# A change to a kernel

A Trainium2 kernel in Tile. Each change is traced through the code before it is run; then its result is given, and at the end why.

## The inputs

From the reference program:

~~~python
D_MODEL = 1024
BATCH = 1
SEQ = 128
DEPTH = 2
DEC_BATCH = 1
DEC_SEQ = 512
PAST_LEN = 128
GRID_W = 64
N_SSD_LAYERS = (DEPTH + 1) // 2
N_FNET_LAYERS = DEPTH // 2
SSD_HEAD_DIM = 64
SSD_HEADS = D_MODEL // SSD_HEAD_DIM
D_SSD = SSD_HEADS * SSD_HEAD_DIM
SSD_STATE = 128
SSD_GROUPS = 4
SSD_CONV = 5
SSD_CHUNK = 128
CONF_CH = D_MODEL
CONF_KERNEL = 31
FNET_GROUPS = 8
D_FF = ((8 * D_MODEL // 3 + 127) // 128) * 128
FFN_CONV = 3
N_MOD = 6
EPS = 1e-6
D_XBC = D_SSD + 2 * SSD_GROUPS * SSD_STATE
D_IN = D_SSD + D_XBC + 2 * SSD_HEADS + 2 * CONF_CH
DT_MIN = 1e-3
DT_MAX = 1e-1
kernel_name = "hybrid_ssd_conformer_fnet_prefix_step"
~~~

The reference program's inputs, by name, type and shape:

~~~text
x_prompt: float32 [1, 128, 1024]
x_sample: float32 [1, 512, 1024]
c: float32 [1, 1024]
state_ssd: float32 [1, 1, 2, 16, 64, 128]
c_ctx: float32 [1024]
w_mod: float32 [2, 1024, 6144]
b_mod: float32 [2, 6144]
g_mix: float32 [2, 1024]
g_ffn: float32 [2, 1024]
w_in: float32 [1, 1024, 5152]
ssd_conv_w: float32 [1, 5, 2048]
ssd_conv_b: float32 [1, 2048]
ssd_dt_bias: float32 [1, 2, 16]
ssd_a_log: float32 [1, 2, 16]
ssd_d: float32 [1, 16]
ssd_norm: float32 [1, 1024]
conf_conv_w: float32 [1, 31, 1024]
conf_conv_b: float32 [1, 1024]
conf_ln_g: float32 [1, 1024]
conf_ln_b: float32 [1, 1024]
w_out: float32 [1, 2048, 1024]
fnet_w: float32 [1, 1024, 1024]
fnet_b: float32 [1, 1024]
ffn_w_up: float32 [2, 1024, 5632]
ffn_conv_w: float32 [2, 3, 3, 5632]
ffn_w_down: float32 [2, 2816, 1024]
norm_f: float32 [1024]
~~~

## The kernel

This version passes the check below.

~~~python
from contextlib import ExitStack
import numpy as np
import concourse.bass as bass
import concourse.tile as tile
from concourse import mybir
F32 = mybir.dt.float32
F32R = mybir.dt.float32r
I32 = mybir.dt.int32
AF = mybir.ActivationFunctionType
ALU = mybir.AluOpType
MULT, ADD, SUB, MIN, MAX = ALU.mult, ALU.add, ALU.subtract, ALU.min, ALU.max
P = 128
D = 1024
KD = D // P
NP_, NS = 128, 512
T = NP_ + NS
D_FF = 2816
NFF = D_FF // P
GRID_W = 64
ROWS = NS // GRID_W
EPS = 1e-6
CK = 31
LOW = 2000
DTAT = 1
ZMID = 0
CPAIRS = ((0,), (1, 2), (3, 4), (5, 6), (7,))
DTAT2 = 4
SCPE = (0,)
MODAT = (13, 14, 15, 16)
LN0 = 16
UP = (18, 18, 19, 19)
CROW = 15
VMODS = {17: 2, 18: 2, 19: 2}
YMODS = (4, 4, 2, 0, 0, 0, 0, 0)
MRAW = 3
BDOWN = (2,) * 8
BUP = {1: 2, 3: 2, 5: 2, 9: 2, 15: 2}
FB = 9
FIRST = (0, NFF, 1)
CHUNKS = ((6, 0), (7, 2), (5, 2), (4, 4))
ZFIRST = 0
ZLEAD = 1
PAD = CK // 2
UW = PAD + NP_ + PAD + NS
OW = UW - PAD
SB = NP_ + PAD
COLS = ((0, NP_, 0), (NP_, NS, 1))
BASE = 192
ALL = (0, 1, T)
SEGS = ((0, 1, 320), (320, 1, 320))
RUNS = ((0, 3, P), (P, 2, P))
def size(s):
    return s[1] * s[2]
def flat(ap, s):
    return ap if s[1] == 1 else ap.rearrange("p (r w) -> p r w", w=s[2])
def tok(ap, s):
    t0, n, w = s
    return ap[:, t0:t0 + w] if n == 1 else ap[:, 0:T].rearrange("p (r w) -> p r w", w=w)[:, t0 // w::2, :]
def part(ps, s, off=0, sub=None):
    o = (512 if s[0] else 512 - size(s) if s != ALL else BASE) + off
    sub = sub or s
    return flat(ps[:, o:o + size(sub)], sub)
def pieces(s):
    t0, n, w = s
    if n > 1:
        return [((0, 1, w), 0, 0), ((2 * w, n - 1, w), w, 1)] if t0 == 0 else [(s, 0, 1)]
    out = []
    for c0, cn, j in COLS:
        lo, hi = max(t0, c0), min(t0 + w, c0 + cn)
        if lo < hi:
            out.append(((lo, 1, hi - lo), lo - t0, j))
    return out
_VEC = [
    ("g_mix", 2 * 8), ("g_ffn", 2 * 8), ("conf_ln_g", 8), ("ssd_norm", 8), ("norm_f", 8),
    ("b_mod", 2 * 48), ("ssd_conv_w", 5 * 16), ("ssd_conv_b", 16),
    ("conf_conv_w", CK * 8), ("conf_conv_b", 8), ("conf_ln_b", 8), ("fnet_b", 8),
]
NGAIN = 56
VOFF = {}
_o = 0
for _n, _c in _VEC:
    VOFF[_n] = _o
    _o += _c
NV = _o
def build(nc, A, O, dbg=None):
    with tile.TileContext(nc) as tc, ExitStack() as st:
        _body(nc, tc, st, A, O, dbg or {})
def _body(nc, tc, st, A, O, dbg):
    PS = bass.MemoryType.PSUM
    one = st.enter_context(tc.tile_pool(name="one", bufs=1))
    wp = st.enter_context(tc.tile_pool(name="wp", bufs=3))
    big = st.enter_context(tc.tile_pool(name="big", bufs=3))
    sm = st.enter_context(tc.tile_pool(name="sm", bufs=2))
    psa = st.enter_context(tc.tile_pool(name="psa", bufs=3, space=PS))
    psm_ = tc.tile_pool(name="psm", bufs=2, space=PS)
    psm = psm_.__enter__()
    dr = st.enter_context(tc.tile_pool(name="dr", bufs=1, space=bass.MemoryType.DRAM))
    V, S, G, PE = nc.vector, nc.scalar, nc.gpsimd, nc.tensor
    state = {"n": 0, "pool": None}
    def acc():
        state["n"] += 1
        pool, tag = (state["pool"], "accm") if state["pool"] and state["n"] % 4 == 0 else (psa, "acc")
        return pool.tile([P, 1024], F32, tag=tag, name=tag)
    def misc():
        return acc()[:, 0:512] if state["pool"] else psm.tile([P, 512], F32, tag="misc", name="misc")
    cond = one.tile([P, KD, 2], F32, name="cond")
    S.dma_start(cond, A["cond"])
    vec = one.tile([P, NV], F32, name="vec")
    S.dma_start(vec, A["vec"])
    con = one.tile([P, 3 * P], F32, name="con")
    S.dma_start(con, A["consts"])
    ident = con[:, 0:P]
    masks = con[:, P:3 * P].rearrange("p (d q) -> p d q", d=2)
    V.tensor_scalar_mul(vec[:, 0:NGAIN], vec[:, 0:NGAIN], -0.5 / D)
    def vc(name, i):
        return vec[:, VOFF[name] + i:VOFF[name] + i + 1]
    def vs(name, i, n):
        return vec[:, VOFF[name] + i:VOFF[name] + i + n]
    ones = one.tile([P, P], F32, name="ones")
    V.memset(ones, 1.0)
    eps = one.tile([P, 1], F32, name="eps")
    V.memset(eps, EPS)
    def big_tile(dt, name):
        return big.tile([P, KD, T], dt, tag="big", name=name)
    def mark(name):
        if "_mark" in dbg:
            dbg["_mark"](name, nc.get_next_instruction_name())
    def dump(name, ap):
        if name in dbg:
            nc.sync.dma_start(dbg[name], ap)
    def weights(src, m, k0=0, nk=KD):
        raw = wp.tile([P, nk, P], F32, tag="raw", name="raw", bufs=5)
        nc.sync.dma_start(raw, src[m][:, k0:k0 + nk, :])
        return split(raw)
    def split(raw, pool=wp, tags=("wh", "wl"), bufs=3):
        shape = list(raw.shape)
        wh = pool.tile(shape, F32R, tag=tags[0], name="wh", bufs=bufs)
        S.copy(wh, raw)
        wl = pool.tile(shape, F32R, tag=tags[1], name="wl", bufs=bufs)
        G.tensor_tensor(wl, raw, wh.bitcast(F32), op=SUB)
        return wh, wl
    def mtile_k(ps, w, act, k, n, segs=SEGS):
        (wh, wl), (ah, al) = w, act
        for p, (wt, at) in enumerate(((wh, ah), (wh, al), (wl, ah))):
            for s in segs:
                PE.matmul(part(ps, s), lhsT=wt[:, k, :], rhs=tok(at, s), start=(k == 0 and p == 0), stop=(k == n - 1 and p == 2))
    def mtile(ps, w, acts, segs=SEGS):
        for k, act in enumerate(acts):
            mtile_k(ps, w, act, k, len(acts), segs)
    def acts_of(h, l, ks=range(KD)):
        return [(h[:, k, 0:T], l[:, k, 0:T]) for k in ks]
    sc_ = one.tile([P, KD, 2], F32, name="sc_")
    S.activation(sc_, cond, AF.Silu)
    modc = [one.tile([P, 48, 2], F32, name=f"modc{l}") for l in range(2)]
    modA = [[one.tile([P, KD, 2], F32, name=f"A{l}{w}") for w in range(2)] for l in range(2)]
    def mod_tensor(pool, l, w):
        raw = pool.tile([P, KD, P], F32, tag="raw", name="mraw", bufs=MRAW if pool is not wp else 5)
        nc.sync.dma_start(raw, A["w_mod"][l][w])
        ps = misc()
        for k in range(KD):
            PE.matmul(ps[0:2, 0:P], lhsT=sc_[:, k, :], rhs=raw[:, k, :], start=(k == 0), stop=(k == KD - 1))
        mr = sm.tile([P, 384], F32, tag="sqt", name="mrow", bufs=3)[0:2, 0:P]
        S.copy(mr, ps[0:2, 0:P])
        def columns():
            pt = misc()
            PE.transpose(pt[:, 0:2], mr, ident[0:2, 0:2])
            V.tensor_scalar(modc[l][:, w, :], pt[:, 0:2], vc("b_mod", 48 * l + w), None, op0=ADD)
        return columns
    def cond_rows(pool, **kw):
        rows = [pool.tile([P, D], F32, name=f"crow{j}", **kw) for j in range(2)]
        for j in range(2):
            nc.sync.dma_start(rows[j], A["condr"][j:j + 1, :].broadcast_to([P, D]))
        return rows
    def mod_vector(raw, junk, crow, l, i):
        nc.sync.dma_start(raw, A["w_modT"][l][P * i:P * i + P, :])
        n = D // junk.shape[-1]
        m = sm.tile([P, 4], F32, tag="mm", name="mm")
        for j in range(2):
            for o in range(n):
                cs_ = slice(D // n * o, D // n * (o + 1))
                V.scalar_tensor_tensor(junk, in0=raw[:, cs_], scalar=1.0, in1=crow[j][:, cs_], op0=MULT, op1=MULT,
                                       accum_out=m[:, 2 * o + j:2 * o + j + 1])
        b = vc("b_mod", 48 * l + i)
        if n == 1:
            V.tensor_scalar(modc[l][:, i, :], m[:, 0:2], b, None, op0=ADD)
        else:
            V.scalar_tensor_tensor(modc[l][:, i, :], in0=m[:, 0:2], scalar=b, in1=m[:, 2:4], op0=ADD, op1=ADD)
    def mod_scale(l, which, gname, ks=slice(0, KD)):
        a = modA[l][which]
        k0, n = ks.start, ks.stop - ks.start
        V.scalar_tensor_tensor(a[:, ks, :], in0=modc[l][:, 24 * which + 8 + k0:24 * which + 8 + k0 + n, :], scalar=1.0,
                               in1=vs(gname, 8 * l + k0, n)[:, :, None].broadcast_to([P, n, 2]), op0=ADD, op1=MULT)
        return a
    def rsqrt_table(after):
        t = sm.tile([P, 1], F32, tag="gb", name="tab")
        S.activation(t, after, AF.Abs_reciprocal_sqrt, scale=0.0, bias=eps)
    def rstd(ps, out):
        n = out.shape[-1]
        y = sm.tile([P, 384], F32, tag="sqt", name="ry", bufs=3)[:, 0:n]
        S.activation(y, ps, AF.Abs_reciprocal_sqrt, scale=1.0 / D, bias=eps)
        V.tensor_tensor(out, y, y, op=MULT)
        V.scalar_tensor_tensor(out, in0=ps, scalar=D * EPS, in1=out, op0=ADD, op1=MULT)
        V.scalar_tensor_tensor(out, in0=out, scalar=-3.0 * D, in1=y, op0=ADD, op1=MULT)
    def square_tile(s):
        return flat(sm.tile([P, 384], F32, tag="sqt", name="sqt", bufs=3)[:, 0:size(s)], s)
    class SumSq:
        def __init__(self, bc=None):
            self.a = sm.tile([P, T], F32, tag="ssq", name="ssq", bufs=1)
            self.last = {}
            self.bc = bc or sm.tile([P, T], F32, tag="yss", name="bc", bufs=1)
        def add(self, x_ap, k, s):
            if k == 0:
                t = tok(self.a, s)
            else:
                t = square_tile(s)
            S.activation(t, tok(x_ap, s), AF.Square)
            if k == KD - 1:
                self.last[s] = t
            elif k:
                V.tensor_tensor(tok(self.a, s), tok(self.a, s), t, op=ADD)
        def finish(self, s, o):
            ps = misc()[:, 0:size(s)]
            for i, a in enumerate((tok(self.a, s), self.last[s])):
                PE.matmul(flat(ps, s), lhsT=ones, rhs=a, start=(i == 0), stop=(i == 1))
            bc = self.bc[:, o:o + size(s)]
            rstd(ps, bc)
            return bc
    def modulated(t, x, bc, a, k, s):
        for sub, o, j in pieces(s):
            V.scalar_tensor_tensor(tok(t, sub), in0=tok(x[:, k, :], sub), scalar=a[:, k, j:j + 1],
                                   in1=flat(bc[:, o:o + size(sub)], sub), op0=MULT, op1=MULT)
    def norm_split(x, bc, a, sh, k, xh, xl, s):
        t = sm.tile([P, T], F32, tag="hmt", name="hmt", bufs=2)
        modulated(t, x, bc, a, k, s)
        for sub, o, j in pieces(s):
            S.activation(tok(xh[:, k, :], sub), tok(t, sub), AF.Identity, bias=sh[:, k, j:j + 1])
            V.scalar_tensor_tensor(tok(xl[:, k, :], sub), in0=tok(t, sub), scalar=sh[:, k, j:j + 1],
                                   in1=tok(xh[:, k, :], sub).bitcast(F32), op0=ADD, op1=SUB)
    def residual(x, m, ps, gt, s):
        for sub, o, j in pieces(s):
            last = V.scalar_tensor_tensor(tok(x[:, m, :], sub), in0=part(ps, s, o, sub), scalar=gt[:, m, j:j + 1],
                                          in1=tok(x[:, m, :], sub), op0=MULT, op1=ADD)
        return last
    def product(src, k0, acts, segs, after, tiles=range(KD)):
        for m in tiles:
            ps = acc()
            mtile(ps, weights(src, m, k0, len(acts)), acts, segs)
            after(m, ps)
    def ffn_norm(l, x):
        a2, sh2 = mod_scale(l, 1, "g_ffn"), modc[l][:, 24:32, :]
        xh, xl = big_tile(F32R, "xh"), big_tile(F32R, "xl")
        def then(bc, s):
            mark(f"ffnorm{l}")
            for k in range(KD):
                norm_split(x, bc, a2, sh2, k, xh, xl, s)
        return xh, xl, then
    def by_segment(src, k0, acts, x, gt, segs, then):
        ss = SumSq()
        for i, s in enumerate(segs):
            def after(m, ps):
                residual(x, m, ps, gt, s)
                ss.add(x[:, m, :], m, s)
                if m == 0:
                    rsqrt_table(x[:, m, s[0]:s[0] + 1])
            product(src, k0, acts, (s,), after)
            then(ss.finish(s, i * size(segs[0])), s)
    def transition(src, k0, acts, x, gt, then):
        n = len(acts) // 2
        product(src, k0, acts[:n], SEGS, lambda m, ps: residual(x, m, ps, gt, ALL))
        by_segment(src, k0 + n, acts[n:], x, gt, SEGS, then)
    mark("startup")
    w_in = A["w_in"]
    xin = big_tile(F32, "xin")
    xh, xl = big_tile(F32R, "xh"), big_tile(F32R, "xl")
    acts = acts_of(xh, xl)
    sh, a1 = modc[0][:, 0:8, :], modA[0][0]
    with tc.tile_pool(name="sp", bufs=1) as sp:
        for k in range(0, KD, 2):
            nc.sync.dma_start(xin[:, k:k + 2, 0:T], A["xT"][:, k:k + 2, :])
        crow = cond_rows(sp)
        rsqrt_table(eps)
        junk = sp.tile([P, D], F32, name="junk0")
        ss = SumSq()
        for k in range(KD):
            for s in SEGS:
                ss.add(xin[:, k, :], k, s)
        bc0 = ss.bc
        for s in SEGS:
            ss.finish(s, s[0])
        for t in crow:
            S.activation(t, t, AF.Silu)
        def first_weights(src, m):
            raw = wp.tile([P, KD, src.shape[-1]], F32, tag="raw", name="raw", bufs=5)
            nc.sync.dma_start(raw, src[m])
            return split(raw, sp, (f"fh{m}", f"fl{m}"), 1)
        mods = {}
        def mod_start(k):
            if k < KD:
                mods[k] = [mod_tensor(sp, 0, w) for w in ((k, 8 + k) if k in SCPE else (k,))]
                if k not in SCPE:
                    raw = sp.tile([P, D], F32, tag="rawv", name="rawv", bufs=MRAW)
                    mod_vector(raw, junk, crow, 0, 8 + k)
        def norm_tile(k):
            if k < KD:
                for f in mods[k]:
                    f()
                mod_scale(0, 0, "g_mix", slice(k, k + 1))
                norm_split(xin, bc0, a1, sh, k, xh, xl, ALL)
        mod_start(0)
        mod_start(1)
        norm_tile(0)
        first = [(acc()[0:32, :], first_weights(A["w_dt"], 0)), (acc(), first_weights(w_in, 32)), (acc(), weights(w_in, 24))]
        for k in range(KD):
            mod_start(k + 2)
            norm_tile(k + 1)
            for ps, w in first:
                mtile_k(ps, w, acts[k], k, KD)
        pd, pg0, pa0 = (ps for ps, _ in first)
    dump("xh", xh.bitcast(F32)[:, :, 0:T])
    mx = tc.tile_pool(name="mx", bufs=1)
    mxp = mx.__enter__()
    def t640(name):
        return mxp.tile([P, T], F32, tag="t640", name=name, bufs=5)
    mark("dt")
    rows = mxp.tile([P, 80], F32, name="rows")
    S.dma_start(rows, A["rows"].broadcast_to([P, 80]))
    dtb, alog, dsk = rows[:, 0:32], rows[:, 32:64], rows[:, 64:80]
    def h640(name):
        return sm.tile([P, T], F32, tag="hmt", name=name, bufs=2)
    def s160(name):
        return mxp.tile([P, 5, 32], F32, name=name)
    dtr = h640("dtr")
    S.copy(dtr[0:32, :], pd[0:32, BASE:BASE + T])
    dt, la, acs, eacs, dte, cdec = (s160(n) for n in ("dt", "la", "acs", "eacs", "dte", "cdec"))
    nega = mxp.tile([P, 32], F32, name="nega")
    acsd = dr.tile([2, 32, T], F32, name="acsd")
    def time_steps():
        mark("dt")
        pt = misc()
        for c in range(5):
            PE.transpose(pt[:, 32 * c:32 * c + 32], dtr[0:32, P * c:P * c + P], ident[0:32, 0:32])
        dtmp = [h640("dtmp0"), h640("dtmp1")]
        x_, e_, den, r_, r2, pol = (dtmp[i // 4][:, 160 * (i % 4):160 * (i % 4) + 160].rearrange("p (c w) -> p c w", c=5) for i in range(6))
        for c in range(5):
            V.tensor_tensor(x_[:, c, :].rearrange("p (g d h) -> p g d h", g=4, d=2),
                            pt[:, 32 * c:32 * c + 32].rearrange("p (d g h) -> p g d h", d=2, g=4),
                            dtb.rearrange("p (g d h) -> p g d h", g=4, d=2), op=ADD)
        S.activation(e_, x_, AF.Abs)
        S.activation(e_, e_, AF.Exp, scale=-1.0)
        S.activation(nega, alog, AF.Exp)
        V.tensor_scalar_add(den, e_, 2.0)
        V.reciprocal(den, den)
        V.tensor_tensor(r_, e_, den, op=MULT)
        V.tensor_tensor(r2, r_, r_, op=MULT)
        V.tensor_scalar(pol, r2, 2.0 / 17, 2.0 / 15, op0=MULT, op1=ADD)
        for n in (13, 11, 9, 7, 5, 3, 1):
            V.tensor_tensor(pol, pol, r2, op=MULT)
            V.tensor_scalar_add(pol, pol, 2.0 / n)
        V.tensor_tensor(pol, pol, r_, op=MULT)
        V.scalar_tensor_tensor(dt, in0=x_, scalar=0.0, in1=pol, op0=MAX, op1=ADD)
        V.scalar_tensor_tensor(la, in0=dt, scalar=-1.0, in1=nega[:, None, :].broadcast_to([P, 5, 32]), op0=MULT, op1=MULT)
        dump("dt", dt)
    def time_steps2():
        mark("dt")
        lav = la.rearrange("p c (g d h) -> p c g d h", g=4, d=2)
        pc = misc()
        for d in range(2):
            PE.matmul(pc[:, 80 * d:80 * d + 80], lhsT=masks[:, d, :], rhs=lav[:, :, :, d, :], start=True, stop=True)
        PE.matmul(pc[:, 160:320], lhsT=ones, rhs=la.rearrange("p c w -> p (c w)"), start=True, stop=True)
        for d in range(2):
            V.tensor_copy(acs.rearrange("p c (g d h) -> p c g d h", g=4, d=2)[:, :, :, d, :],
                          pc[:, 80 * d:80 * d + 80].rearrange("p (c g h) -> p c g h", c=5, g=4))
        S.activation(eacs, acs, AF.Exp)
        S.activation(cdec, pc[:, 160:320].rearrange("p (c w) -> p c w", c=5), AF.Exp)
        V.tensor_tensor(dte, pc[:, 160:320].rearrange("p (c w) -> p c w", c=5), acs, op=SUB)
        S.activation(dte, dte, AF.Exp)
        V.tensor_tensor(dte, dte, dt, op=MULT)
        for d in range(2):
            pr = acc()
            for c in range(5):
                PE.matmul(pr[0:32, P * c:P * c + P], lhsT=la[:, c, :], rhs=masks[:, d, :], start=True, stop=True)
            ar = h640("ar")
            S.copy(ar[0:32, :], pr[0:32, 0:T])
            S.dma_start(acsd[d], ar[0:32, :])
        mark("glu")
    mark("glu")
    ut = big.tile([P, KD * UW + PAD], F32, tag="bigu", name="u", bufs=1)
    u = ut[:, PAD:PAD + KD * UW].rearrange("p (k w) -> p k w", w=UW)[:, :, 0:T]
    uv = ut[:, 0:KD * UW].rearrange("p (k w) -> p k w", w=UW)
    for o in (0, PAD + NP_):
        V.memset(uv[:, :, o:o + PAD], 0.0)
    V.memset(ut[:, KD * UW:], 0.0)
    usum = sm.tile([P, T], F32, tag="ssq", name="usum", bufs=1)
    def long_conv(pair):
        o = {i: mxp.tile([P, OW], F32, tag="lc", name="lc", bufs=2) for i in pair}
        for k in range(CK - 1):
            for i in pair:
                w, x = vc("conf_conv_w", 8 * k + i), ut[:, UW * i + k:UW * i + k + OW]
                if k == 0:
                    V.tensor_scalar(o[i], x, w, vc("conf_conv_b", i), op0=MULT, op1=ADD)
                else:
                    V.scalar_tensor_tensor(o[i], in0=x, scalar=w, in1=o[i], op0=MULT, op1=ADD)
        for b0, n, _ in COLS:
            for i in pair:
                at = PAD * (1 if b0 else 0) + b0
                V.scalar_tensor_tensor(u[:, i, b0:b0 + n], in0=ut[:, UW * i + at + CK - 1:UW * i + at + CK - 1 + n],
                                       scalar=vc("conf_conv_w", 8 * (CK - 1) + i), in1=o[i][:, at:at + n], op0=MULT, op1=ADD)
    for i in range(8):
        if i == 0:
            pg, pa = pg0, pa0
        else:
            pg = acc()
            mtile(pg, weights(w_in, 32 + i), acts)
        sg = t640("sg")
        S.activation(sg, pg[:, BASE:BASE + T], AF.Sigmoid)
        if i:
            pa = acc()
            mtile(pa, weights(w_in, 24 + i), acts)
        V.tensor_tensor(uv[:, i, PAD:PAD + NP_], pa[:, BASE:BASE + NP_], sg[:, 0:NP_], op=MULT)
        V.tensor_tensor(uv[:, i, 2 * PAD + NP_:2 * PAD + T], pa[:, BASE + NP_:BASE + T], sg[:, NP_:T], op=MULT)
        if i == DTAT:
            time_steps()
        if i == DTAT2:
            time_steps2()
    mark("conv31")
    with tc.high_priority(offset=-LOW):
        for pair in CPAIRS:
            long_conv(pair)
            done = [i for p in CPAIRS[:CPAIRS.index(pair)] for i in p]
            for i in pair:
                if len(done) == 1:
                    G.tensor_tensor(usum, u[:, done[0], :], u[:, i, :], op=ADD)
                elif done and not (pair == CPAIRS[-1] and i == pair[-1]):
                    G.tensor_tensor(usum, usum, u[:, i, :], op=ADD)
                done.append(i)
    dump("u", u[:, :, 0:T])
    mark("x")
    yT = big_tile(F32, "yT")
    yss = sm.tile([P, T], F32, tag="yss", name="yss", bufs=1)
    def gate(k):
        ps = acc()
        mtile(ps, weights(w_in, k), acts)
        S.activation(yT[:, k, :], ps[:, BASE:BASE + T], AF.Silu)
    def short_conv(m, name):
        ps = acc()
        mtile(ps, weights(w_in, KD + m), acts)
        a = t640("cv" + name)
        S.activation(a, ps[:, BASE:BASE + T], AF.Identity, scale=vc("ssd_conv_w", 2 * 16 + m), bias=vc("ssd_conv_b", m))
        for j in (0, 1, 3, 4):
            d = j - 2
            for b0, n, _ in COLS:
                lo, hi = max(0, -d), n - max(0, d)
                V.scalar_tensor_tensor(a[:, b0 + lo:b0 + hi], in0=ps[:, BASE + b0 + lo + d:BASE + b0 + hi + d],
                                       scalar=vc("ssd_conv_w", j * 16 + m), in1=a[:, b0 + lo:b0 + hi], op0=MULT, op1=ADD)
        S.activation(a, a, AF.Silu)
        return a
    def bc4(ap):
        return ap[:, :, None].broadcast_to([P, ap.shape[1], 64])
    def heads(ap):
        return ap.rearrange("p (h w) -> p h w", w=64)
    def project(g, r):
        r["xs"], r["xb"] = [], []
        def x(h):
            r["xs"].append(short_conv(2 * g + h, f"x{h}"))
        def b():
            r["bt"] = short_conv(8 + g, "b")
            for c in range(5):
                ps = misc()
                for i, s in enumerate(r["xs"] + [r["bt"]]):
                    PE.transpose(ps[:, P * i:P * i + P], s[:, P * c:P * c + P], ident)
                t = mxp.tile([P, 384], F32, tag="xb", name="xb", bufs=8)
                S.copy(t, ps[:, 0:384])
                r["xb"].append(t)
        def c():
            r["ct"] = short_conv(12 + g, "c")
        return [lambda: x(0), lambda: x(1), b, c]
    def col(t, g, c, d):
        return t[:, c, 8 * g + 4 * d:8 * g + 4 * d + 4]
    def state_step(r, g, d, c, h):
        xdd = mxp.tile([P, 256], F32, tag="xdd", name="xdd", bufs=2)
        G.tensor_tensor(heads(xdd), heads(r["xb"][c][:, 0:256]), bc4(col(dte, g, c, d)), op=MULT)
        ps = misc()
        PE.matmul(ps[:, 0:256], lhsT=r["xb"][c][:, 256:384], rhs=xdd, start=True, stop=True)
        hn = mxp.tile([P, 256], F32, tag=f"hst{d}", name="hn", bufs=(2, 5)[d])
        if h is None:
            S.copy(hn, ps[:, 0:256])
            nc.sync.dma_start(O["st"][d][:, 256 * g:256 * g + 256], hn)
        else:
            hd = mxp.tile([P, 256], F32, tag="hd", name="hd", bufs=1)
            G.tensor_tensor(heads(hd), heads(h), bc4(col(cdec, g, c, d)), op=MULT)
            V.tensor_tensor(hn, ps[:, 0:256], hd, op=ADD)
        return hn
    def states(r, g):
        for d in range(2):
            state_step(r, g, d, 0, None)
        h0 = []
        for d in range(2):
            t = mxp.tile([P, 256], F32, tag=f"hst{d}", name="h0", bufs=(2, 5)[d])
            S.dma_start(t, A["h0"][d][:, 256 * g:256 * g + 256])
            h0.append(t)
        r["hf"], r["hb"] = {1: h0[0]}, {4: h0[1]}
        for c in (4, 3, 2):
            r["hb"][c - 1] = state_step(r, g, 1, c, r["hb"][c])
    def scan_load(i):
        g, c = divmod(i, 5)
        Q[i]["e"] = []
        for d in range(2):
            pool, tag, n = (sm, "hmt", 2) if i % 3 == 2 else (mxp, "e", 4)
            e = pool.tile([P, 4, P], F32, tag=tag, name="e", bufs=n)
            EQ.dma_start(e, acsd[d:d + 1, 8 * g + 4 * d:8 * g + 4 * d + 4, P * c:P * c + P].broadcast_to([P, 4, P]))
            Q[i]["e"].append(e)
    def scan_a(r, g, c, q):
        cs_ = slice(P * c, P * c + P)
        q["xd"] = []
        for d in range(2):
            e = q["e"][d]
            for h in range(4):
                i = 8 * g + 4 * d + h
                S.activation(e[:, h, :], e[:, h, :], AF.Relu, scale=-1.0, bias=acs[:, c, i:i + 1])
            S.activation(e, e, AF.Exp, scale=-1.0)
            x = mxp.tile([P, 256], F32, tag="xd", name="xd", bufs=3)
            G.tensor_tensor(heads(x), heads(r["xb"][c][:, 0:256]), bc4(col(dt, g, c, d)), op=MULT)
            q["xd"].append(x)
        y = mxp.tile([P, 256], F32, tag="y", name="y", bufs=3)
        G.tensor_tensor(heads(y), heads(r["xb"][c][:, 0:256]), bc4(dsk[:, 4 * g:4 * g + 4]), op=MULT)
        q["y"] = y
        ps = misc()
        PE.matmul(ps[:, 0:P], lhsT=r["bt"][:, cs_], rhs=r["ct"][:, cs_], start=True, stop=True)
        cm = mxp.tile([P, 2, P], F32, tag="cm", name="cm", bufs=2)
        V.tensor_tensor(cm, ps[:, None, 0:P].broadcast_to([P, 2, P]), masks, op=MULT)
        q["cm"] = cm
    def scan_b(r, g, c, q):
        cs_ = slice(P * c, P * c + P)
        for d in range(2):
            last = V.tensor_tensor(q["e"][d], q["e"][d], q["cm"][:, d:d + 1, :].broadcast_to([P, 4, P]), op=MULT)
        ps = q["ps"] = misc()
        y = q["y"]
        for h in range(4):
            hs = slice(64 * h, 64 * h + 64)
            for d in range(2):
                PE.matmul(ps[:, P + 64 * h:P + 64 * h + 64], lhsT=q["e"][d][:, h, :], rhs=q["xd"][d][:, hs], start=(d == 0), stop=(d == 1))
        if c:
            po = misc()
            for d, hp in ((0, r["hf"][c]), (1, r["hb"][c])):
                PE.matmul(po[:, 256 * d:256 * d + 256], lhsT=r["ct"][:, cs_], rhs=hp, start=True, stop=True)
            t1 = q["t1"] = mxp.tile([P, 512], F32, tag="t1", name="t1", bufs=1)
            V.tensor_tensor(heads(t1), heads(po[:, 0:512]), bc4(eacs[:, c, 8 * g:8 * g + 8]), op=MULT)
            G.tensor_tensor(y, y, t1[:, 0:256], op=ADD)
            G.tensor_tensor(y, y, t1[:, 256:512], op=ADD)
            if c < 4:
                r["hf"][c + 1] = state_step(r, g, 0, c, r["hf"][c])
        return last
    def scan_c(r, g, c, q):
        cs_ = slice(P * c, P * c + P)
        ps, y = q["ps"], q["y"]
        V.tensor_tensor(y, ps[:, P:P + 256], y, op=ADD)
        for h in range(2):
            PE.transpose(ps[:, 384 * h:384 * h + P], y[:, P * h:P * h + P], ident)
        for h in range(2):
            k = 2 * g + h
            V.tensor_tensor(yT[:, k, cs_], ps[:, 384 * h:384 * h + P], yT[:, k, cs_], op=MULT)
        if g == 3:
            ynorm(c)
        elif c == 4:
            for h in range(2):
                k = 2 * g + h
                if k == 0:
                    S.activation(yss, yT[:, k, :], AF.Square)
                else:
                    for s in SEGS:
                        t = square_tile(s)
                        S.activation(t, tok(yT[:, k, :], s), AF.Square)
                        G.tensor_tensor(tok(yss, s), tok(yss, s), t, op=ADD)
    def ynorm(c):
        mark("ynorm")
        cs_ = slice(P * c, P * c + P)
        sq = sm.tile([P, 384], F32, tag="sqt", name="ysq", bufs=3)[:, 0:2 * P]
        S.activation(sq.rearrange("p (k t) -> p k t", k=2), yT[:, 6:8, cs_], AF.Square)
        ps = misc()
        for i, a in enumerate((yss[:, cs_], sq[:, 0:P], sq[:, P:2 * P])):
            PE.matmul(ps[:, 0:P], lhsT=ones, rhs=a, start=(i == 0), stop=(i == 2))
        rstd(ps[:, 0:P], yss[:, cs_])
    for k in range(ZFIRST):
        gate(k)
    mark("proj0")
    R = [{} for _ in range(4)]
    for f in project(0, R[0]):
        f()
    for k in range(ZFIRST, ZFIRST + ZMID):
        gate(k)
    fillers = [[] for _ in range(20)]
    for k in range(ZFIRST + ZMID, KD):
        fillers[max(0, 5 * (k // 2) - ZLEAD + 2 * (k % 2))].append(lambda k=k: gate(k))
    for g in range(1, 4):
        for n, f in enumerate(project(g, R[g])):
            fillers[5 * g - 5 + n].append(f)
    todo0 = list(range(16, 48))
    def mods():
        for f in [mod_tensor(wp, 0, todo0.pop(0)) for _ in range(2)]:
            f()
    L = {}
    def ln_mean():
        mark("ln")
        ps = acc()
        for s in SEGS:
            for i, a in enumerate((usum, u[:, CPAIRS[-1][-1], :])):
                PE.matmul(part(ps, s), lhsT=ones, rhs=tok(a, s), start=(i == 0), stop=(i == 1))
        L["mu"] = ps[:, BASE:BASE + T]
        L["ss"] = SumSq(mxp.tile([P, OW], F32, tag="lc", name="lnbc", bufs=2)[:, 0:T])
    def ln_center(i):
        mark("ln")
        V.scalar_tensor_tensor(u[:, i, :], in0=L["mu"], scalar=-1.0 / D, in1=u[:, i, :], op0=MULT, op1=ADD)
        for s in SEGS:
            L["ss"].add(u[:, i, :], i, s)
    def ln_rstd():
        mark("ln")
        for s in SEGS:
            L["ss"].finish(s, s[0])
    def ln_apply(i):
        mark("ln")
        if i == 0:
            L["h"], L["l"] = big_tile(F32R, "uh"), big_tile(F32R, "ul")
        t = t640("lnt")
        V.tensor_tensor(t, u[:, i, 0:T], L["ss"].bc, op=MULT)
        S.activation(t, t, AF.Silu, scale=vc("conf_ln_g", i), bias=vc("conf_ln_b", i))
        S.copy(L["h"][:, i, :], t)
        G.tensor_tensor(L["l"][:, i, :], t, L["h"][:, i, :].bitcast(F32), op=SUB)
        if i == KD - 1:
            x = L["x"] = big.tile([P, KD, T], F32, tag="bigu", name="x", bufs=1)
            for k in range(KD):
                nc.sync.dma_start(x[:, k, 0:T], A["xT"][:, k, :])
    gt = modc[0][:, 16:24, :]
    def u_product(m):
        mark("wout")
        product(A["w_out"], KD, acts_of(L["h"], L["l"]), SEGS, lambda m, ps: residual(L["x"], m, ps, gt, ALL), (m, m + 1))
    def mod_rows():
        L["crow"] = cond_rows(wp, tag="raw", bufs=5)
        for t in L["crow"]:
            S.activation(t, t, AF.Silu)
    fillers[CROW].append(mod_rows)
    for i in MODAT:
        fillers[i].append(mods)
    fillers[LN0].append(ln_mean)
    fillers[LN0] += [lambda i=i: ln_center(i) for i in range(KD)]
    fillers[LN0 + 1].append(ln_rstd)
    fillers[LN0 + 1] += [lambda i=i: ln_apply(i) for i in range(KD)]
    for i in range(4):
        fillers[UP[i]].append(lambda i=i: u_product(2 * i))
    Q = [{} for _ in range(20)]
    EQ = nc.sync
    for i in range(-2, 21):
        mark(f"scan{i}")
        if i + 2 < 20:
            scan_load(i + 2)
        if 0 <= i + 1 < 20:
            g, c = divmod(i + 1, 5)
            if c == 0:
                states(R[g], g)
            scan_a(R[g], g, c, Q[i + 1])
        if 0 <= i < 20:
            mark(f"fill{i}")
            for f in fillers[i]:
                f()
            mark(f"scan{i}")
            g, c = divmod(i, 5)
            ins = scan_b(R[g], g, c, Q[i])
            with tc.issue_after(ins.ins):
                for _ in range(VMODS.get(i, 0)):
                    raw = wp.tile([P, D], F32, tag="raw", name="raw", bufs=5)
                    mod_vector(raw, t640("junk")[:, 0:512], L["crow"], 0, todo0.pop(0))
        if 0 <= i - 1 < 20:
            g, c = divmod(i - 1, 5)
            scan_c(R[g], g, c, Q[i - 1])
    dump("ytok", yT)
    mx.__exit__(None, None, None)
    psm_.__exit__(None, None, None)
    state["pool"] = st.enter_context(tc.tile_pool(name="psn", bufs=1, space=PS))
    yp_ = tc.tile_pool(name="yp", bufs=1)
    yp = yp_.__enter__()
    x = L["x"]
    mark("y")
    yh = yp.tile([P, KD, T], F32R, name="yh")
    yl = yp.tile([P, KD, T], F32R, name="yl")
    for k in range(KD):
        V.scalar_tensor_tensor(yT[:, k, :], in0=yT[:, k, :], scalar=vc("ssd_norm", k), in1=yss, op0=MULT, op1=MULT)
        S.copy(yh[:, k, :], yT[:, k, :])
        G.tensor_tensor(yl[:, k, :], yT[:, k, :], yh[:, k, :].bitcast(F32), op=SUB)
    dump("yh", yh.bitcast(F32)[:, :, 0:T])
    mark("wout")
    mm = yp.tile([P, 4, D], F32, name="mm0")
    def after_y(m, ps):
        with tc.issue_after(residual(x, m, ps, gt, ALL).ins):
            for _ in range(min(YMODS[m], len(todo0))):
                w = todo0.pop(0)
                mod_vector(mm[:, 1 + w % 3, :], mm[:, 0, :], L["crow"], 0, w)
    product(A["w_out"], 0, acts_of(yh, yl)[:4], SEGS, after_y)
    xh, xl, then = ffn_norm(0, x)
    by_segment(A["w_out"], 4, acts_of(yh, yl)[4:], x, gt, SEGS, then)
    dump("x1", x[:, :, 0:T])
    yp_.__exit__(None, None, None)
    def ffn(l, x, xh, xl, background, segs, then):
        mark(f"ffn{l}")
        acts = acts_of(xh, xl)
        wup, wdn = A["ffn_w_up"][l], A["ffn_w_down"][l]
        gt = modc[l][:, 40:48, :]
        with tc.tile_pool(name=f"ff{l}", bufs=1) as fp:
            cw = fp.tile([P, 9 * 44], F32, name="cw")
            S.dma_start(cw, A["ffn_conv_w"][l])
            def conv(ps, m):
                a = fp.tile([P, T], F32, tag="cv", name="cva", bufs=4)
                def w(r, c):
                    i = (3 * r + c) * 44 + m
                    return cw[:, i:i + 1]
                S.mul(a, ps[:, BASE:BASE + T], w(1, 1))
                for c in (0, 2):
                    d = c - 1
                    lo, hi = max(0, -d), NP_ - max(0, d)
                    V.scalar_tensor_tensor(a[:, lo:hi], in0=ps[:, BASE + lo + d:BASE + hi + d], scalar=w(1, c),
                                           in1=a[:, lo:hi], op0=MULT, op1=ADD)
                av = a[:, NP_:T].rearrange("p (r c) -> p r c", c=GRID_W)
                pv = ps[:, BASE + NP_:BASE + T].rearrange("p (r c) -> p r c", c=GRID_W)
                for r in range(3):
                    for c in range(3):
                        if r == 1 and c == 1:
                            continue
                        dr_, dc = r - 1, c - 1
                        r0, r1 = max(0, -dr_), ROWS - max(0, dr_)
                        c0, c1 = max(0, -dc), GRID_W - max(0, dc)
                        last = V.scalar_tensor_tensor(av[:, r0:r1, c0:c1], in0=pv[:, r0 + dr_:r1 + dr_, c0 + dc:c1 + dc],
                                               scalar=w(r, c), in1=av[:, r0:r1, c0:c1], op0=MULT, op1=ADD)
                return a, last
            ps0 = {}
            def first_up():
                w = [weights(wup, b) for b in FIRST]
                ps0.update((b, acc()) for b in FIRST)
                for k in range(KD):
                    for b, w_ in zip(FIRST, w):
                        mtile_k(ps0[b], w_, acts[k], k, KD, SEGS[:1])
                for b, w_ in zip(FIRST, w):
                    mtile(ps0[b], w_, acts, SEGS[1:])
            def up(j):
                cv = []
                for b in (j, NFF + j):
                    ps = ps0.get(b)
                    if ps is None:
                        ps = acc()
                        mtile(ps, weights(wup, b), acts)
                    c, last = conv(ps, b)
                    cv.append(c)
                S.activation(cv[1], cv[1], AF.Silu)
                G.tensor_tensor(cv[0], cv[0], cv[1], op=MULT)
                h_ = fp.tile([P, T], F32R, tag="fh", name="fh", bufs=FB)
                l_ = fp.tile([P, T], F32R, tag="fl", name="fl", bufs=FB)
                S.copy(h_, cv[0])
                G.tensor_tensor(l_, cv[0], h_.bitcast(F32), op=SUB)
                background(last, BUP.get(j, 0))
                return h_, l_
            def after(m, ps):
                background(residual(x, m, ps, gt, ALL), BDOWN[m])
            first_up()
            pend = None
            k0 = 0
            for n, at in CHUNKS:
                us = []
                for i in range(n):
                    us.append(up(k0 + i))
                    if i + 1 == at and pend:
                        product(wdn, *pend, SEGS, after)
                pend = (k0, us)
                k0 += n
            by_segment(wdn, *pend, x, gt, segs, then)
    mark("modl1")
    mm = big_tile(F32, "mm1").rearrange("p k t -> p (k t)").rearrange("p (i d) -> p i d", d=D)
    crow = [mm[:, j, :] for j in range(2)]
    for j in range(2):
        nc.sync.dma_start(crow[j], A["condr"][j:j + 1, :].broadcast_to([P, D]))
        S.activation(crow[j], crow[j], AF.Silu)
    todo = [(0, i) for i in todo0] + [(1, i) for i in range(48)]
    def background(ins, n):
        with tc.issue_after(ins.ins):
            for l, i in [todo.pop(0) for _ in range(min(n, len(todo)))]:
                mod_vector(mm[:, 3 + i % 2, :], mm[:, 2, :], crow, l, i)
    A3, sh1, gt1 = modA[1][0], modc[1][:, 0:8, :], modc[1][:, 16:24, :]
    H = NS // 2
    F = {}
    sh2x = one.tile([P, KD], F32, name="sh2x")
    def fourier_norm(bc, s):
        mark("fnorm")
        if s == RUNS[0]:
            mod_scale(1, 0, "g_mix")
            V.tensor_scalar_mul(sh2x, sh1[:, :, 1], 2.0)
            F["h"], F["l"] = big_tile(F32R, "fxh"), big_tile(F32R, "fxl")
        runs, pair = pieces(s)[:-1], pieces(s)[-1]
        (ta, n, w), o, j = pair
        for k in range(KD):
            t = sm.tile([P, T], F32, tag="hmt", name="hmt", bufs=2)
            modulated(t, x, bc, A3, k, s)
            xh, xl = F["h"][:, k, 0:T], F["l"][:, k, 0:T]
            for sub, o, j in runs:
                S.activation(tok(xh, sub), tok(t, sub), AF.Identity, bias=sh1[:, k, j:j + 1])
                V.scalar_tensor_tensor(tok(xl, sub), in0=tok(t, sub), scalar=sh1[:, k, j:j + 1],
                                       in1=tok(xh, sub).bitcast(F32), op0=ADD, op1=SUB)
            f = sm.tile([P, 384], F32, tag="sqt", name="f", bufs=3)[:, 0:2 * P].rearrange("p (s t) -> p s t", s=2)
            lo, hi = t[:, ta:ta + w], t[:, ta + 2 * w:ta + 3 * w]
            V.scalar_tensor_tensor(f[:, 0, :], in0=lo, scalar=sh2x[:, k:k + 1], in1=hi, op0=ADD, op1=ADD)
            V.tensor_tensor(f[:, 1, :], lo, hi, op=SUB)
            fh, fl = tok(xh, pair[0]), tok(xl, pair[0])
            S.copy(fh, f)
            G.tensor_tensor(fl, f, fh.bitcast(F32), op=SUB)
    ffn(0, x, xh, xl, background, RUNS, fourier_norm)
    assert not todo
    dump("x2", x[:, :, 0:T])
    mark("fnorm")
    with tc.tile_pool(name="fn", bufs=1) as fn:
        def table(name, n):
            th, tl = (fn.tile([P, n], F32R, name=name + v) for v in "hl")
            for o in range(0, n, 1024):
                cs_ = slice(o, min(n, o + 1024))
                raw = wp.tile([P, cs_.stop - o], F32, tag="raw", name=name, bufs=5)
                S.dma_start(raw, A[name][:, cs_])
                S.copy(th[:, cs_], raw)
                G.tensor_tensor(tl[:, cs_], raw, th[:, cs_].bitcast(F32), op=SUB)
            return th, tl
        d1h, d1l = table("dft1", 256)
        dsh, dsl = table("dfts", 2048)
        dp = fn.tile([P, 256], F32, name="dp")
        S.dma_start(dp, A["dftp"])
        xh, xl = F["h"], F["l"]
        mark("dft")
        gb = fn.tile([P, KD, 2], F32, name="gb")
        V.tensor_tensor(gb, gt1, vs("fnet_b", 0, KD)[:, :, None].broadcast_to([P, KD, 2]), op=MULT)
        vp = fn.tile([P, KD, 256], F32, name="vp")
        for g in range(KD):
            ps = misc()[:, 0:256]
            for p, (at, tt) in enumerate(((xh, d1h), (xl, d1h), (xh, d1l))):
                PE.matmul(ps, lhsT=at[:, g, 0:P], rhs=tt, start=(p == 0), stop=(p == 2))
            S.copy(vp[:, g, :], ps)
        fh, fl = big_tile(F32R, "fh"), fn.tile([P, KD, T], F32R, name="fl")
        tv = [t.rearrange("p (o t s k) -> p o t s k", o=2, t=2, s=2) for t in (dsh, dsl)]
        B = [{} for _ in range(KD)]
        def channels(g, half):
            if half:
                B[g]["ps"] = acc()
            ps = B[g]["ps"]
            for o in range(2):
                src = slice(P * (1 + half + 2 * o), P * (2 + half + 2 * o))
                for p, (at, tt) in enumerate(((xh, d1h), (xl, d1h), (xh, d1l))):
                    PE.matmul(ps[:, 512 * half + 256 * o:512 * half + 256 * o + 256], lhsT=at[:, g, src], rhs=tt, start=(p == 0), stop=(p == 2))
            if not half:
                vh = B[g]["h"] = wp.tile([P, 4, 256], F32R, tag="wh", name="vh", bufs=3)
                vl = B[g]["l"] = wp.tile([P, 4, 256], F32R, tag="wl", name="vl", bufs=3)
                pv = ps.rearrange("p (c n) -> p c n", n=256)
                S.copy(vh, pv)
                V.tensor_tensor(vl, pv, vh.bitcast(F32), op=SUB)
        def tokens(g):
            vh, vl = B[g]["h"], B[g]["l"]
            ps = acc()
            for s in range(2):
                PE.matmul(ps[:, 0:P], lhsT=vp[:, g, P * s:P * s + P], rhs=dp[:, P * s:P * s + P], start=(s == 0), stop=(s == 1))
            for o in range(2):
                n = 0
                for t in range(2):
                    for s in range(2):
                        for vt, tt in ((vh, tv[0]), (vl, tv[0]), (vh, tv[1])):
                            PE.matmul(ps[:, 512 + H * o:512 + H * o + H], lhsT=vt[:, 2 * t + o, P * s:P * s + P], rhs=tt[:, o, t, s, :],
                                      start=(n == 0), stop=(n == 11))
                            n += 1
            S.copy(fh[:, g, 0:NP_], ps[:, 0:P])
            V.tensor_tensor(fl[:, g, 0:NP_], ps[:, 0:P], fh[:, g, 0:NP_].bitcast(F32), op=SUB)
            po = ps[:, 512:1024].rearrange("p (o m) -> p o m", o=2)
            hv = fh[:, g, NP_:T].rearrange("p (m o) -> p o m", o=2)
            lv = fl[:, g, NP_:T].rearrange("p (m o) -> p o m", o=2)
            S.copy(hv, po)
            V.tensor_tensor(lv, po, hv.bitcast(F32), op=SUB)
        channels(0, 1)
        channels(1, 1)
        channels(0, 0)
        channels(1, 0)
        for g in range(KD):
            tokens(g)
            for c0, cn, j in COLS:
                G.tensor_scalar(x[:, g, c0:c0 + cn], x[:, g, c0:c0 + cn], gb[:, g, j:j + 1], None, op0=ADD)
            if g + 2 < KD:
                channels(g + 2, 1)
                channels(g + 2, 0)
        dump("fh", fh.bitcast(F32)[:, :, 0:T])
        mark("fnetw")
        xh, xl, then = ffn_norm(1, x)
        transition(A["fnet_w"], 0, acts_of(fh, fl), x, gt1, then)
    dump("x3", x[:, :, 0:T])
    def final(bc, s):
        mark("final")
        for k in range(KD):
            V.scalar_tensor_tensor(tok(x[:, k, :], s), in0=tok(x[:, k, :], s), scalar=vc("norm_f", k), in1=bc, op0=MULT, op1=MULT)
            nc.sync.dma_start(O["yT"][:, k, s[0]:s[0] + s[2]], tok(x[:, k, :], s))
    ffn(1, x, xh, xl, lambda *a: None, SEGS, final)
def _cols(a):
    a = np.asarray(a)
    r = a.reshape(-1, a.shape[-1] // P, P)
    return r.transpose(2, 0, 1).reshape(P, -1)
def _tiles(w):
    *n, r, c = w.shape
    w = w.reshape(*n, r // P, P, c // P, P)
    return np.moveaxis(w, (-2, -3, -4), (-4, -3, -2))
def _tables():
    i = np.arange(P)
    up = (i[:, None] <= i[None, :]).astype(np.float64)
    consts = np.concatenate([np.eye(P), up, up.T], 1)
    def cs(n, rows, cols, sign, norm):
        ang = 2 * np.pi * (np.outer(rows, cols) % n) / n
        return np.cos(ang) * norm, sign * np.sin(ang) * norm
    dft1 = np.concatenate(cs(P, i, i, 1, 1.0), 1)
    dftp = np.concatenate(cs(NP_, i, i, -1, 1 / np.sqrt(NP_ * P)), 1)
    l = np.arange(NS // 2)
    both = [np.stack(cs(NS, l, 2 * l + o, -1, 1 / np.sqrt(NS * P))) for o in range(2)]
    dfts = np.stack(both).reshape(2, 2, 2, P, NS // 2).transpose(3, 0, 2, 1, 4).reshape(P, -1)
    return {k: np.ascontiguousarray(v, dtype=np.float32) for k, v in
            (("consts", consts), ("dft1", dft1), ("dftp", dftp), ("dfts", dfts))}
def host_arrays(inputs):
    a = {k: np.asarray(v) for k, v in inputs.items()}
    x = np.concatenate([a["x_prompt"][0], a["x_sample"][0]], 0)
    out = {
        "xT": x.reshape(T, KD, P).transpose(2, 1, 0),
        "cond": np.stack([a["c_ctx"].reshape(KD, P), a["c"].reshape(KD, P)], 0).transpose(2, 1, 0),
        "h0": a["state_ssd"].reshape(2, D, P).transpose(0, 2, 1),
        "vec": np.concatenate([_cols(a[n]) for n, _ in _VEC], 1),
    }
    order = lambda t: t.reshape(2, 4, 4).transpose(1, 0, 2).reshape(32)
    out["rows"] = np.concatenate([order(a["ssd_dt_bias"][0]), order(a["ssd_a_log"][0]), a["ssd_d"][0]])[None, :]
    out["condr"] = np.concatenate([a["c_ctx"].reshape(1, D), a["c"].reshape(1, D)], 0)
    out["w_mod"] = _tiles(a["w_mod"])
    out["w_modT"] = a["w_mod"].transpose(0, 2, 1)
    out["ffn_conv_w"] = np.stack([_cols(t) for t in a["ffn_conv_w"]])
    w = a["w_in"][0]
    out["w_in"] = _tiles(np.concatenate([w[:, :3 * D], w[:, 3 * D + 32:]], 1))
    out["w_dt"] = w[:, 3 * D:3 * D + 32].reshape(1, KD, P, 32).transpose(0, 2, 1, 3)
    out["w_out"], out["fnet_w"] = _tiles(a["w_out"][0]), _tiles(a["fnet_w"][0])
    out["ffn_w_up"], out["ffn_w_down"] = _tiles(a["ffn_w_up"]), _tiles(a["ffn_w_down"])
    out.update(_tables())
    return {k: np.ascontiguousarray(v) for k, v in out.items()}
def kernel(**inputs):
    import concourse.bacc as _bacc
    from concourse.bass_utils import run_bass_kernel_spmd as _run
    nc = _bacc.Bacc("TRN2", target_bir_lowering=False, num_devices=1)
    arrays = host_arrays(inputs)
    A = {k: nc.dram_tensor("in_" + k, v.shape, F32, kind="ExternalInput").ap() for k, v in arrays.items()}
    O = {"yT": nc.dram_tensor("yT", (P, KD, T), F32, kind="ExternalOutput").ap(),
         "st": nc.dram_tensor("st", (2, P, D), F32, kind="ExternalOutput").ap()}
    build(nc, A, O)
    r = _run(nc, [{"in_" + k: v for k, v in arrays.items()}], core_ids=[0])
    y = r.results[0]["yT"].transpose(2, 1, 0).reshape(T, D)
    s = r.results[0]["st"].transpose(0, 2, 1).reshape(1, 1, 2, 16, 64, 128)
    return (np.ascontiguousarray(y[None, :NP_]), np.ascontiguousarray(y[None, NP_:]), np.ascontiguousarray(s))
~~~

## The check

Each version is built for the chip and then run in the instruction-level simulator with its race detector on. The run must end, and the outputs must be finite and agree with the reference within bounds. A version can fail by a data race, a semaphore race, a deadlock, NaN or inf, wrong values, a read of memory that it has not written, or a refusal by the build. The simulator fills memory that was never written with NaN and refuses most reads of bytes that still belong to an earlier tile. Tile gives a tile its slot at its first write; tiles of one tag take their slots in the order in which the code first writes them, while other ready work may be reordered; a deadlock over slots is found when the kernel is built.

## Change 1, to the kernel above

~~~diff
--- before.py
+++ after.py
@@ -33,8 +33,9 @@
 VMODS = {17: 2, 18: 2, 19: 2}
 YMODS = (4, 4, 2, 0, 0, 0, 0, 0)
 MRAW = 3
-BDOWN = (2,) * 8
-BUP = {1: 2, 3: 2, 5: 2, 9: 2, 15: 2}
+MODS0 = ({1: 2, 3: 2, 5: 2, 9: 2}, ((2,) * 8, (2,) * 8, (0,) * 8))
+MODS1 = ({}, ((1,) * 8, (0,) * 8, (0,) * 8))
+MODSF = (1,) * 8
 FB = 9
 FIRST = (0, NFF, 1)
 CHUNKS = ((6, 0), (7, 2), (5, 2), (4, 4))
@@ -247,10 +248,12 @@
             mtile(ps, weights(src, m, k0, len(acts)), acts, segs)
             after(m, ps)
     def ffn_norm(l, x):
-        a2, sh2 = mod_scale(l, 1, "g_ffn"), modc[l][:, 24:32, :]
+        a2, sh2 = modA[l][1], modc[l][:, 24:32, :]
         xh, xl = big_tile(F32R, "xh"), big_tile(F32R, "xl")
         def then(bc, s):
             mark(f"ffnorm{l}")
+            if s[0] == 0:
+                mod_scale(l, 1, "g_ffn")
             for k in range(KD):
                 norm_split(x, bc, a2, sh2, k, xh, xl, s)
         return xh, xl, then
@@ -264,9 +267,9 @@
                     rsqrt_table(x[:, m, s[0]:s[0] + 1])
             product(src, k0, acts, (s,), after)
             then(ss.finish(s, i * size(segs[0])), s)
-    def transition(src, k0, acts, x, gt, then):
+    def transition(src, k0, acts, x, after, gt, then):
         n = len(acts) // 2
-        product(src, k0, acts[:n], SEGS, lambda m, ps: residual(x, m, ps, gt, ALL))
+        product(src, k0, acts[:n], SEGS, after)
         by_segment(src, k0 + n, acts[n:], x, gt, SEGS, then)
     mark("startup")
     w_in = A["w_in"]
@@ -698,8 +701,10 @@
     by_segment(A["w_out"], 4, acts_of(yh, yl)[4:], x, gt, SEGS, then)
     dump("x1", x[:, :, 0:T])
     yp_.__exit__(None, None, None)
-    def ffn(l, x, xh, xl, background, segs, then):
+    def ffn(l, x, xh, xl, mods, segs, then):
         mark(f"ffn{l}")
+        background = big_background()
+        mods_up, mods_down = mods
         acts = acts_of(xh, xl)
         wup, wdn = A["ffn_w_up"][l], A["ffn_w_down"][l]
         gt = modc[l][:, 40:48, :]
@@ -753,33 +758,37 @@
                 l_ = fp.tile([P, T], F32R, tag="fl", name="fl", bufs=FB)
                 S.copy(h_, cv[0])
                 G.tensor_tensor(l_, cv[0], h_.bitcast(F32), op=SUB)
-                background(last, BUP.get(j, 0))
+                background(last, mods_up.get(j, 0))
                 return h_, l_
-            def after(m, ps):
-                background(residual(x, m, ps, gt, ALL), BDOWN[m])
+            def after(n, m, ps):
+                background(residual(x, m, ps, gt, ALL), mods_down[n][m])
             first_up()
             pend = None
             k0 = 0
-            for n, at in CHUNKS:
+            for c, (n, at) in enumerate(CHUNKS):
                 us = []
                 for i in range(n):
                     us.append(up(k0 + i))
                     if i + 1 == at and pend:
-                        product(wdn, *pend, SEGS, after)
+                        product(wdn, *pend, SEGS, lambda m, ps: after(c - 1, m, ps))
                 pend = (k0, us)
                 k0 += n
             by_segment(wdn, *pend, x, gt, segs, then)
-    mark("modl1")
-    mm = big_tile(F32, "mm1").rearrange("p k t -> p (k t)").rearrange("p (i d) -> p i d", d=D)
-    crow = [mm[:, j, :] for j in range(2)]
-    for j in range(2):
-        nc.sync.dma_start(crow[j], A["condr"][j:j + 1, :].broadcast_to([P, D]))
-        S.activation(crow[j], crow[j], AF.Silu)
     todo = [(0, i) for i in todo0] + [(1, i) for i in range(48)]
-    def background(ins, n):
-        with tc.issue_after(ins.ins):
-            for l, i in [todo.pop(0) for _ in range(min(n, len(todo)))]:
-                mod_vector(mm[:, 3 + i % 2, :], mm[:, 2, :], crow, l, i)
+    class Background:
+        def __init__(self, rows, junk, raws):
+            self.crow, self.junk, self.raws, self.n = rows, junk, raws, 0
+            for j in range(2):
+                nc.sync.dma_start(rows[j], A["condr"][j:j + 1, :].broadcast_to([P, D]))
+                S.activation(rows[j], rows[j], AF.Silu)
+        def __call__(self, ins, n):
+            with tc.issue_after(ins.ins):
+                for l, i in [todo.pop(0) for _ in range(min(n, len(todo)))]:
+                    mod_vector(self.raws(), self.junk, self.crow, l, i)
+    def big_background():
+        mm = big_tile(F32, "mm").rearrange("p k t -> p (k t)").rearrange("p (i d) -> p i d", d=D)
+        n = iter(range(100))
+        return Background([mm[:, j, :] for j in range(2)], mm[:, 2, :], lambda: mm[:, 3 + next(n) % 2, :])
     A3, sh1, gt1 = modA[1][0], modc[1][:, 0:8, :], modc[1][:, 16:24, :]
     H = NS // 2
     F = {}
@@ -807,8 +816,7 @@
             fh, fl = tok(xh, pair[0]), tok(xl, pair[0])
             S.copy(fh, f)
             G.tensor_tensor(fl, f, fh.bitcast(F32), op=SUB)
-    ffn(0, x, xh, xl, background, RUNS, fourier_norm)
-    assert not todo
+    ffn(0, x, xh, xl, MODS0, RUNS, fourier_norm)
     dump("x2", x[:, :, 0:T])
     mark("fnorm")
     with tc.tile_pool(name="fn", bufs=1) as fn:
@@ -827,6 +835,8 @@
         S.dma_start(dp, A["dftp"])
         xh, xl = F["h"], F["l"]
         mark("dft")
+        junk = fn.tile([P, 512], F32, name="junk")
+        background = Background([fn.tile([P, D], F32, name=f"fcrow{j}") for j in range(2)], junk, lambda: wp.tile([P, D], F32, tag="raw", name="raw", bufs=5))
         gb = fn.tile([P, KD, 2], F32, name="gb")
         V.tensor_tensor(gb, gt1, vs("fnet_b", 0, KD)[:, :, None].broadcast_to([P, KD, 2]), op=MULT)
         vp = fn.tile([P, KD, 256], F32, name="vp")
@@ -878,22 +888,25 @@
         channels(1, 0)
         for g in range(KD):
             tokens(g)
-            for c0, cn, j in COLS:
-                G.tensor_scalar(x[:, g, c0:c0 + cn], x[:, g, c0:c0 + cn], gb[:, g, j:j + 1], None, op0=ADD)
             if g + 2 < KD:
                 channels(g + 2, 1)
                 channels(g + 2, 0)
         dump("fh", fh.bitcast(F32)[:, :, 0:T])
         mark("fnetw")
         xh, xl, then = ffn_norm(1, x)
-        transition(A["fnet_w"], 0, acts_of(fh, fl), x, gt1, then)
+        def after(m, ps):
+            background(residual(x, m, ps, gt1, ALL), MODSF[m])
+            for c0, cn, j in COLS:
+                S.activation(x[:, m, c0:c0 + cn], x[:, m, c0:c0 + cn], AF.Identity, bias=gb[:, m, j:j + 1])
+        transition(A["fnet_w"], 0, acts_of(fh, fl), x, after, gt1, then)
     dump("x3", x[:, :, 0:T])
     def final(bc, s):
         mark("final")
         for k in range(KD):
             V.scalar_tensor_tensor(tok(x[:, k, :], s), in0=tok(x[:, k, :], s), scalar=vc("norm_f", k), in1=bc, op0=MULT, op1=MULT)
             nc.sync.dma_start(O["yT"][:, k, s[0]:s[0] + s[2]], tok(x[:, k, :], s))
-    ffn(1, x, xh, xl, lambda *a: None, SEGS, final)
+    ffn(1, x, xh, xl, MODS1, SEGS, final)
+    assert not todo
 def _cols(a):
     a = np.asarray(a)
     r = a.reshape(-1, a.shape[-1] // P, P)
~~~

### Trace

**Step 1. The diff, hunk by hunk.**
- Constants: `BDOWN`/`BUP` become `MODS0`, `MODS1` and `MODSF`, the counts of modulation columns computed in the background.
- `ffn_norm`: `mod_scale(l, 1, ...)` moves into `then`, on the segment with `s[0] == 0`. It writes `modA[l][1]` and reads `modc[l][:, 32:40]`.
- `transition`: takes an `after` for its first product.
- `ffn`: builds its own `background` on a `big` tile. `after` gets a chunk index.
- `Background`/`big_background`: hold rows, junk and raw buffers. `mm` now has tag `big` once per layer.
- The assert on `todo` moves to the end.
- `fn` pool: `junk` [P,512] and two `fcrow` [P,1024], with raws from `wp` tag `raw`.
- The `gb` addition moves from GpSimd, before the product, to ScalarE, after the residual.
- `ffn(1)` receives `MODS1` in place of an empty background.

**Step 2. How many columns are in `todo`?** `todo0` starts as 16..47, 32 entries. `MODAT` has four slots, and `mods` pops two in each: 16..23 go. `VMODS` pops 2+2+2: 24..29. `YMODS = (4, 4, 2, ...)` pops 30..39. Eight remain, 40..47 of layer 0. So `todo` is those eight plus 48 of layer 1, 56 in all. The new counts are 8 (`MODS0` up), 16+16 (`MODS0` down), 8 (`MODSF`) and 8 (`MODS1`), 56 in all. The moved `assert not todo` is therefore met.

**Step 3. Layer 0 gates, first use.** Chunk 0 runs `up(0)`..`up(5)`. The entries at j = 1, 3, 5 pop 40..45. Chunk 1 has `at=2`, so after `up(7)` the first down product runs with `c - 1 = 0`; the lambda is called inside `product` at once, so `c` is 1 there. At m=0 `residual` reads column 40, already written, then two pops write 46 and 47. At m=6 `residual` reads column 46, written six trips earlier. Layer 0 gates are in order.

**Step 4. Layer 1 shift and scale for `fourier_norm`.** The pops at m=1..7 of that product give layer 1 columns 0..13. `up(9)`, still in chunk 1, gives 14 and 15. Chunk 2's product, index 1, pops 16..31. Chunk 3's product has index 2 and pops none. `mod_scale(1, 0, ...)` reads 8..15 and `sh1` reads 0..7, all written by then. `gt1`, columns 16..23, is complete for `gb` and the transition.

**Step 5. `ffn_norm(1)`.** It needs shift 24..31, written in ffn 0, and scale 32..39. Transition's first product runs m=0..7, and each `after` calls `background(residual(...), MODSF[m])` with one pop: 32..39. `mod_scale` now runs in `then`, called after `by_segment`'s first segment product, so it follows all eight writes. `SEGS[0]` starts at 0 and `SEGS[1]` at 320, so it is called once and first. For layer 0, columns 32..39 were popped in `after_y` trips 0..2, before `then`. This move holds.

**Step 6. Who writes the ffn 1 gates?** `gt = modc[l][:, 40:48, :]` with l=1. After step 5 `todo` holds exactly layer 1's 40..47. `mods_up` is `{}`, so `mods_up.get(j, 0)` is 0 for every `up(0)`..`up(7)` before the first down product, and nothing is popped there. Then `product(wdn, *pend, SEGS, ...)` calls `background(residual(x, m, ps, gt, ALL), mods_down[n][m])`. Python evaluates the argument first, so `residual` is traced before the pop.

Trip m=0: `residual` reads `gt[:, 0, j:j + 1]`, which is `modc[1][:, 40, j]`, for both j. Only then does the pop call `mod_vector(..., 1, 40)`, whose last line writes `modc[l][:, i, :]`. Trip m=3: reads column 43, then writes 43. Trip m=7: reads 47, then writes 47. Each gate is read one step before its own write.

Could any other line write these bytes? `modc1` is a `bufs=1` tile of pool `one`; its writers are `columns()` in `mod_tensor` and `mod_vector`. `mod_tensor` is called with l=0 only. No memset covers it. Could the scheduler reverse the pair? The traced order makes it read-then-write, and `tc.issue_after(ins.ins)` additionally queues the pop's VectorE instructions behind the residual's last one. The read therefore comes first on every schedule.

**Step 7. What the read returns.** Columns 40..47 of `modc1` hold never-written bytes, which the simulator fills with NaN. They enter as the scalar operand of `V.scalar_tensor_tensor` and are multiplied into `x[:, m, :]`, so all eight tiles of `x`, and then `yT`, would be NaN.

**Step 8. Remaining places.** Does `fn` still fit? It grows by 2048+8192 bytes to d1 2048, dfts 16384, dp 1024, junk 2048, rows 8192, gb 64, vp 8192 and fl 20480, which is 58432. The `mx` pool, alive with the same outer SBUF pools, totals about 63 KB, so space closes.

Slots of `big`: in ffn 0 `xh`, `xl` and `mm` fill three, as before. In ffn 1 `mm` follows `fh`, `xh`, `xl`; it takes `fh`'s slot once the transition's matmuls have read it, and `F["h"]`/`F["l"]` were finished with before `xh`/`xl`. No cycle appears.

`junk` has 512 columns, so `n = 2` and `m[:, 0:4]` is fully written before the final op reads it. The `gb` bias is a [P,1] SBUF operand, legal on ScalarE, and follows `residual` on the same `x` range; Tile orders the two. `by_segment`'s residual and square reads come later in the trace.

**Step 9. Forecast.** Everything before ffn 1 should run properly. The first failure expected is the m=0 residual of ffn 1's first down product, reading `modc[1]` column 40 before anything has written it, certain on every schedule. NaN in the output would be its consequence, so the unwritten read ranks first.

Verdict before the run: it reads memory that it has not written, or goes out of bounds (chance of passing: 3 in 100).

### Result

The version read memory that it had not written, or went out of bounds.

~~~text
RuntimeError: Attempt to read data for sbuf tensor modc1_89 (id: 13) accessed memory that's uninitialized
~~~

## Trying a fix

Step 6 found this fault. The message's modc1 (allocation suffix 89, id 13) is layer 1's modulation tile, and its uninitialized bytes are gate column 40, which trip m=0 reads before its pop. `MODS1` must write columns 40..47 before the first down product.

~~~diff
--- before.py
+++ after.py
@@ -35,5 +35,5 @@
 MRAW = 3
 MODS0 = ({1: 2, 3: 2, 5: 2, 9: 2}, ((2,) * 8, (2,) * 8, (0,) * 8))
-MODS1 = ({}, ((1,) * 8, (0,) * 8, (0,) * 8))
+MODS1 = ({1: 2, 3: 2, 5: 2, 7: 2}, ((0,) * 8, (0,) * 8, (0,) * 8))
 MODSF = (1,) * 8
 FB = 9
~~~

With two pops each at `up(1)`, `up(3)`, `up(5)` and `up(7)`, columns 40..47 are written before the first down product, which follows `up(7)`. The count stays 56, so `assert not todo` holds, and no space is added. The pops follow ffn 0's pattern on `mm`. The main risk is a hidden fault in the code after the first error, such as the reuse of the slot of `fh` by `mm`; nothing in the code points to one. Chance of passing: 92 in 100.

The patched version passed the check.

The run confirms that the patched version builds, stays finite and matches the reference; it was not run on a chip. The patch cures the fault: columns 40..47 get their writes before the first down product. It gives up running these eight pops beside that product. Popping column 40 in `up(7)` and column 41+m after each residual for m=0..6 would keep most of them there; no run tested that. The try's "must write columns 40..47 before the first down product" is therefore stricter than needed: column 40+m has to be written only before the residual of trip m. The message names `modc1`, not column 40, which comes from the code.

## Why change 1 failed

The rule is that each column needs its write traced before its first read; change 1 broke it for the gates of layer 1, because `background(residual(x, m, ps, gt, ALL), mods_down[n][m])` evaluates its argument first. Before the change, ffn 0 finished all 56 columns (58 places: 10 in `BUP`, 48 in three `BDOWN` products) and `assert not todo` stood ahead of ffn 1. On a chip (not run) no write supplies the gates before these reads, so leftover bytes would scale the residual: harm, by the code alone.

The trace in hindsight. Step 6 decided it, by running m=0, 3 and 7 and seeing that `residual` is evaluated before the pop. The recount agrees: 56 columns in `todo`, 8+16+16+8+8 popped, and 58432 bytes in the `fn` pool. The first result settles that the build admits the version and that `modc1` is the tile read. That the patched version passes after only `MODS1` changed bears out step 6's order. The NaN spread in step 7 was not seen, because the simulator stopped at a read.

To carry over. When work that fills a shared table is spread into later loops, compare each entry's write with its first read trip by trip, including the order in which a call's arguments are evaluated; matching totals and an end assert do not show that order.
